# A change to a kernel

A Trainium2 kernel in raw Bass. Each change is traced through the code before it is run; then its result is given, and at the end why.

## The inputs

From the reference program:

~~~python
D_MODEL = 2048
BATCH = 1
SEQ = 256
DEPTH = 2
HEAD_DIM = 128
D_MIX = D_MODEL
A_VDIM = 2 * HEAD_DIM
A_HEADS = (D_MIX // 2) // A_VDIM
B_HEADS = (D_MIX // 4) // HEAD_DIM
C_HEADS = (D_MIX // 4) // HEAD_DIM
IDX_HEADS = 16
IDX_DIM = 128
D_FF = 4 * D_MODEL
N_BUCKETS = 32
MAX_DISTANCE = 128
N_BIAS_HEADS = A_HEADS + C_HEADS
TOPK_CAP = 256
Q_BLOCK = 128
ALPHA = (2 * DEPTH) ** 0.25
INIT_BETA = (8 * DEPTH) ** -0.25
LN_EPS = 1e-5
RMS_EPS = 1e-5
NEG_INF = -1e30
SPLIT_SIZES = [
    A_HEADS * 2 * HEAD_DIM,
    A_HEADS * 2 * HEAD_DIM,
    A_HEADS * A_VDIM,
    B_HEADS * HEAD_DIM,
    B_HEADS * HEAD_DIM,
    B_HEADS * HEAD_DIM,
    C_HEADS * HEAD_DIM,
    C_HEADS * HEAD_DIM,
    C_HEADS * HEAD_DIM,
    IDX_HEADS * IDX_DIM,
    IDX_DIM,
    IDX_HEADS,
]
N_IN = sum(SPLIT_SIZES)
SPLIT_POINTS = [int(v) for v in np.cumsum(SPLIT_SIZES)[:-1]]
kernel_name = 'hybrid_diff_stickbreak_dsa_deepnorm'
_drawn_inputs = setup_inputs
def setup_inputs(seed: int = 0) -> dict:
    key = jax.random.key(seed)
    ks = jax.random.split(key, 16)
    f32 = jnp.float32
    x = jax.random.normal(ks[0], (BATCH, SEQ, D_MODEL), f32)
    w_in = jax.random.normal(ks[1], (DEPTH, D_MODEL, N_IN), f32) * D_MODEL ** -0.5
    w_out = jax.random.normal(ks[2], (DEPTH, D_MIX, D_MODEL), f32) * (D_MIX ** -0.5 * INIT_BETA)
    lam_vecs = jax.random.normal(ks[3], (DEPTH, 4, HEAD_DIM), f32) * 0.1
    a_norm_g = 1.0 + 0.02 * jax.random.normal(ks[4], (DEPTH, A_VDIM), f32)
    b_norm_g = 1.0 + 0.02 * jax.random.normal(ks[5], (DEPTH, B_HEADS * HEAD_DIM), f32)
    c_norm_g = 1.0 + 0.02 * jax.random.normal(ks[6], (DEPTH, C_HEADS * HEAD_DIM), f32)
    idx_k_norm_g = 1.0 + 0.02 * jax.random.normal(ks[7], (DEPTH, IDX_DIM), f32)
    idx_k_norm_b = 0.02 * jax.random.normal(ks[8], (DEPTH, IDX_DIM), f32)
    ln1_g = 1.0 + 0.02 * jax.random.normal(ks[9], (DEPTH, D_MODEL), f32)
    ln1_b = 0.02 * jax.random.normal(ks[10], (DEPTH, D_MODEL), f32)
    w_up = jax.random.normal(ks[11], (DEPTH, D_MODEL, D_FF), f32) * D_MODEL ** -0.5
    w_down = jax.random.normal(ks[12], (DEPTH, D_FF, D_MODEL), f32) * (D_FF ** -0.5 * INIT_BETA)
    ln2_g = 1.0 + 0.02 * jax.random.normal(ks[13], (DEPTH, D_MODEL), f32)
    ln2_b = 0.02 * jax.random.normal(ks[14], (DEPTH, D_MODEL), f32)
    rel_bias = 0.2 * jax.random.normal(ks[15], (N_BUCKETS, N_BIAS_HEADS), f32)
    return {'x': x, 'w_in': w_in, 'w_out': w_out, 'lam_vecs': lam_vecs,
            'a_norm_g': a_norm_g, 'b_norm_g': b_norm_g, 'c_norm_g': c_norm_g,
            'idx_k_norm_g': idx_k_norm_g, 'idx_k_norm_b': idx_k_norm_b,
            'ln1_g': ln1_g, 'ln1_b': ln1_b, 'w_up': w_up, 'w_down': w_down,
            'ln2_g': ln2_g, 'ln2_b': ln2_b, 'rel_bias': rel_bias}
def setup_inputs(seed=0):
    import zlib
    import numpy as np
    out = dict(_drawn_inputs(seed))
    spreads = {}
    factors = {'a_norm_g': 7.092, 'b_norm_g': 7.67, 'c_norm_g': 6.163, 'idx_k_norm_b': 2.836}
    for name, (base, spread) in spreads.items():
        noise = np.random.default_rng([zlib.crc32(name.encode()), seed]).standard_normal(out[name].shape)
        drawn = base * np.exp(spread * noise) if base else spread * noise
        out[name] = __import__('jax').numpy.asarray(drawn.astype(out[name].dtype))
    for name, factor in factors.items():
        out[name] = (out[name] * factor).astype(out[name].dtype)
    return out
~~~

## The kernel

This version passes the check below. Parts that the changes do not touch are left out, as marked.

~~~python
import math
from contextlib import ExitStack
import concourse.bass as bass
import numpy as np
from concourse import mybir
F32 = mybir.dt.float32
F32R = mybir.dt.float32r
ALU = mybir.AluOpType
ACT = mybir.ActivationFunctionType
AX_X = mybir.AxisListType.X
P = 128
LN_EPS = 1e-5
RMS_EPS = 1e-5
NEG_INF = -1e30
TAKEN = -3e38
N_BUCKETS = 32
MAX_DISTANCE = 128
IDX_HEADS = 16
TOPK_CAP = 256
COLS = 512
PAIR = 2
RING = 4
ACT_STEPS_L = 21
DVE_STEPS_L = 152
WARM = 22
AHEAD = 2
def bucket_of(dist):
    half = N_BUCKETS // 2
    if dist < half:
        return max(dist, 0)
    f = np.float32
    large = half + int(f(np.log(f(dist) / f(half))) / f(math.log(MAX_DISTANCE / half)) * f(N_BUCKETS - half))
    return min(large, N_BUCKETS - 1)
def build(nc, x, w_in, w_out, lam_vecs, a_norm_g, b_norm_g, c_norm_g, idx_k_norm_g, idx_k_norm_b,
          ln1_g, ln1_b, w_up, w_down, ln2_g, ln2_b, rel_bias, out):
    _, SEQ, D = x.shape
    DEPTH, _, N_IN = w_in.shape
    D_FF = w_up.shape[2]
    HD = lam_vecs.shape[2]
    N_BIAS = rel_bias.shape[1]
    A_HEADS = D // 2 // (2 * HD)
    TOP_K = min(TOPK_CAP, SEQ // 4)
    SCALE = HD ** -0.5
    IDX_SCALE = IDX_HEADS ** -0.5 * HD ** -0.5
    ALPHA = (2 * DEPTH) ** 0.25
    LAM_INIT = [0.8 - 0.6 * math.exp(-0.3 * layer) for layer in range(DEPTH)]
    KT = D // P
    UNITS = KT // PAIR
    TT = SEQ // P
    HC = COLS // P
    LOAD = 4
    LOADS = KT // LOAD
# ... lines 53 to 55 left out
    A_Q, A_K, A_V, B_Q, B_K, B_V, C_Q, C_K, C_V, I_Q, I_K, I_W, END = at_
    assert END == N_IN
    KW = END - I_K
    GROUPS = [("C", C_Q, C_K, C_V), ("A", A_Q, A_K, A_V),
              ("A", A_Q + COLS, A_K + COLS, A_V + COLS), ("B", B_Q, B_K, B_V)]
    MIX_ROWS = [3 * D // 4 // P, 0, D // 4 // P, D // 2 // P]
    IDX_CHUNKS = IDX_HEADS // HC
    PROJ = [("token", I_K, KW)] + [("feature", I_Q + i * COLS, COLS) for i in range(IDX_CHUNKS)]
    FIRST = len(PROJ)
    for _, q0, k0, v0 in GROUPS:
        PROJ += [("feature", q0, COLS), ("feature", k0, COLS), ("token", v0, COLS)]
    N_PROJ = len(PROJ)
    N_OUT = D // COLS
    OUT0 = N_PROJ
    MLP0 = OUT0 + N_OUT
    QUARTERS = D_FF // D
    UPS = D // COLS
    Q_CHUNKS = UPS + N_OUT
    CHUNKS = MLP0 + QUARTERS * Q_CHUNKS
    KIND = [k for k, _, _ in PROJ] + ["token"] * N_OUT + ["feature"] * UPS + ["token"] * N_OUT + ["feature"]
    WIDTH = [w for _, _, w in PROJ] + [COLS] * (len(KIND) - N_PROJ)
# ... lines 77 to 85 left out
    U_Q = [USES[MLP0 + Q_CHUNKS][b] - USES[MLP0][b] for b in range(HC)]
    U_L = [USES[MLP0][b] + QUARTERS * U_Q[b] for b in range(HC)]
    assert BANKS[MLP0 + Q_CHUNKS] == BANKS[MLP0]
    FEATS = [sum(1 for k in KIND[:c] if k == "feature") for c in range(len(KIND))]
    F_Q, F_L = UPS, FEATS[MLP0] + QUARTERS * UPS
    UNIT_L, UNIT_Q = CHUNKS * UNITS, Q_CHUNKS * UNITS
    FREE_L, FREE_Q = CHUNKS * (UNITS - 1), Q_CHUNKS * (UNITS - 1)
    G = len(GROUPS)
    B_L = G * TT + QUARTERS * KT
    B_Q_ = KT
    T_L = 2 * TT * LOADS
    H_T = TT * LOADS
    N_SOFT = (G - 1) * TT
    with ExitStack() as ctx:
        def sb(name, shape, dt=F32):
            return ctx.enter_context(nc.sbuf_tensor(name, shape, dt))
        def sem(name):
            return ctx.enter_context(nc.semaphore(name))
# ... lines 104 to 142 left out
        pw = ctx.enter_context(nc.psum_tensor("pw", [P, HC, COLS], F32))
        pa = ctx.enter_context(nc.psum_tensor("pa", [P, HC, COLS], F32))
        skew = nc.dram_tensor("skew", [P * N_BIAS, 3 * P], F32, kind="Internal").ap()
        g_a, g_b, g_c = gains[:, 0:2 * HD], gains[:, 256:768], gains[:, 768:1280]
        g_ik, b_ik = gains[:, 1280:1408], gains[:, 1408:1536]
        s_all = work[:, 0:1536]
# ... lines 149 to 151 left out
        mid = work[:, 1536:3072]
# ... lines 153 to 182 left out
        idx_relu = sem("idx_relu")
        idx_added = sem("idx_added")
        scores_ps = sem("scores_ps")
        logits_ready = sem("logits_ready")
        exp_done = sem("exp_done")
        diff_ready = sem("diff_ready")
        pt_ps = sem("pt_ps")
        pt_sb = sem("pt_sb")
        z_ps = sem("z_ps")
        z_sb = sem("z_sb")
        log1p_done = sem("log1p_done")
        keep_ready = sem("keep_ready")
        after_ps = sem("after_ps")
        log_a = sem("log_a")
        a_exp = sem("a_exp")
        a_masked = sem("a_masked")
        o_ps = sem("o_ps")
        rows_scaled = sem("rows_scaled")
        rms_seed = sem("rms_seed")
# ... lines 202 to 217 left out
        dve_step = sem("dve_step")
        act_step = sem("act_step")
        stored = sem("stored")
        passed = sem("passed")
        N_CONSTS = 4
        class Now:
            def __init__(self):
                self.layer, self.quarter = 0, 0
            def value(self, n, per_layer, per_quarter=0):
                v = self.layer * per_layer
                if per_quarter and not (isinstance(self.quarter, int) and self.quarter == 0):
                    v = v + self.quarter * per_quarter
                return v + n
        class Steps:
            def __init__(self, eng, now, semaphore, per_layer):
                self.eng, self.now, self.sem, self.per_layer = eng, now, semaphore, per_layer
                self.n = self.setup = 0
            def did(self, ins):
                ins.then_inc(self.sem, 1)
                self.n += 1
            def wait(self):
                self.eng.wait_ge(self.sem, self.setup + self.now.value(self.n, self.per_layer))
        def apart(eng):
            eng.sem_inc(passed, 1)
# ... lines 242 to 244 left out
        def _(sp):
# ... lines 246 to 250 left out
            def load(c, s, src):
                sp.wait_ge(lo_ready, now.value(c * UNITS + LOAD // PAIR * (s + 1), UNIT_L, UNIT_Q))
                apart(sp)
                nc.sync.dma_start(raw[:, LOAD * s:LOAD * (s + 1), 0:WIDTH[c]], src).then_inc(landed[s], 16)
# ... lines 255 to 287 left out
            def mask(dst, cols, compare, base, mult, step_, fill, init):
                nonlocal n_step
                nc.gpsimd.memset(dst, init).then_inc(pool_step, 1)
                n_step += 1
                pool.wait_ge(pool_step, n_step)
                return nc.gpsimd.affine_select(out=dst, in_=dst, compare_op=compare, fill=fill, base=base,
                                               pattern=[[step_, cols]], channel_multiplier=mult)
# ... lines 295 to 324 left out
            def load_ln(g, b):
                for dst, src in ((ln_g, g), (ln_b, b)):
                    nc.gpsimd.dma_start(dst, src[bass.ds(now.layer, 1), :].broadcast_to([P, D])).then_inc(ln_landed, 16)
            def scale_y(n):
                pool.wait_ge(xt_ps, now.value(n * H_T, T_L))
                apart(pool)
                nc.gpsimd.tensor_scalar(y[:], y[:], ALPHA, 1.0, ALU.mult, ALU.mult).then_inc(y_scaled, 1)
            def add_offset(norm, tiles):
                for j in range(LOADS):
                    cols = slice(j * COLS, (j + 1) * COLS)
                    for t in tiles:
                        pool.wait_ge(gained, now.value((norm - 1) * H_T + TT * j + t + 1, T_L))
                        apart(pool)
                        nc.gpsimd.tensor_tensor(y[:, t, cols], y[:, t, cols], ln_b[:, cols], ALU.add).then_inc(x_ready[t], 1)
# ... lines 339 to 354 left out
        def _(pe):
# ... lines 356 to 395 left out
            def turn_x(norm, j):
                for t in range(TT):
                    n = TT * j + t
                    pe.wait_ge(x_ready[t], now.value(norm * LOADS + j + 1, 2 * LOADS))
                    if n >= HC:
                        pe.wait_ge(a_ready, now.value(norm * H_T + n - HC + 1, T_L))
                    for i in range(HC):
                        last = nc.tensor.transpose(pa[:, n % HC, i * P:(i + 1) * P],
                                                   y[:, t, (HC * j + i) * P:(HC * j + i + 1) * P], ident[:])
                    last.then_inc(xt_ps, 1)
            def keep_warm():
                for _ in range(WARM):
                    nc.tensor.matmul(pa[:, HC - 1, 0:P], ident[:], ident[:], start=True, stop=True)
            def taken(c):
                b = BANKS[c][-1]
                pe.wait_ge(bank_free[b], now.value(USES[c][b] + 2, U_L[b]))
            def turn_k_idx():
                pe.wait_ge(kidx_ready, now.value(1, 1))
                for t in range(TT):
                    last = nc.tensor.transpose(pa[:, 3, t * P:(t + 1) * P], ikw[:, t, 0:HD], ident[:])
                last.then_inc(kidx_ps, 1)
            def row_products(keys, done):
                for h in range(HC):
                    last = nc.tensor.matmul(pa[:, 0, h * P:(h + 1) * P], q_t[:, h, 0:P], keys(h)[:, 0:P], start=True, stop=True)
                last.then_inc(done, 1)
                for h in range(HC):
                    last = nc.tensor.matmul(pa[:, 1 + h // 2, h % 2 * SEQ:(h % 2 + 1) * SEQ], q_t[:, h, P:SEQ], keys(h),
                                            start=True, stop=True)
                last.then_inc(done, 1)
            def index_logits(i):
                taken(1 + i)
                if i == 0:
                    pe.wait_ge(kidx_sb, now.value(1, 1))
                else:
                    pe.wait_ge(idx_relu, now.value(TT * i, TT * IDX_CHUNKS))
                row_products(lambda h: k_idx_t[:], idx_ps)
# ... lines 432 to 447 left out
            def log_after():
                pe.wait_ge(keep_ready, now.value(1, 1))
                keep1 = top[:, 1024:1536].rearrange("p (h t) -> p h t", h=HC)
                for b in range(2):
                    nc.tensor.matmul(pa[:, b, :], later[:], top[:, b * COLS:(b + 1) * COLS], start=True, stop=False)
                    nc.tensor.matmul(pa[:, b, :].rearrange("p (h t) -> p h t", h=2)[:, :, P:SEQ], ones[:],
                                     keep1[:, 2 * b:2 * b + 2, :], start=False, stop=True)
                nc.tensor.matmul(pa[:, 2, :], later[:], top[:, 1024:1536], start=True, stop=True).then_inc(after_ps, 1)
            def turn_probs(g):
                heads = HC if GROUPS[g][0] == "C" else 2
                for t in range(TT):
                    if GROUPS[g][0] == "C":
                        pe.wait_ge(exp_done, now.value(TT * g + t + 1, N_SOFT))
                        src = (S0, S1)[t]
                    else:
                        pe.wait_ge(diff_ready, now.value(TT * (g - 1) + t + 1, 2 * TT))
                        src = (pd0, pd1)[t]
                    for i in range(heads * (t + 1)):
                        h, kt = divmod(i, t + 1)
                        last = nc.tensor.transpose(pa[:, t + i // HC, i % HC * P:(i % HC + 1) * P],
                                                   src[:, h, kt * P:(kt + 1) * P], ident[:])
                    last.then_inc(pt_ps, 1)
            def attend(g):
                kind = GROUPS[g][0]
                heads, width = (2, 2 * HD) if kind == "A" else (HC, HD)
                taken(FIRST + 3 * g + 2)
                if kind == "B":
                    pe.wait_ge(a_masked, now.value(1, 1))
                    a0 = mid[:, 0:1024].rearrange("p (h t) -> p h t", h=HC)
                    a1 = mid[:, 1024:1536].rearrange("p (h t) -> p h t", h=HC)
                for t in range(TT):
                    if kind != "B":
                        pe.wait_ge(pt_sb, now.value(TT * g + t + 1, N_SOFT))
                    for h in range(heads):
                        for kt in range(t + 1):
                            if kind == "B":
                                p_t = a0[:, h, t * P:(t + 1) * P] if kt == 0 else a1[:, h, :]
                            else:
                                o = heads * P * t + (h * (t + 1) + kt) * P
                                p_t = mid[:, o:o + P]
                            last = nc.tensor.matmul(pa[:, t, h * width:(h + 1) * width], p_t,
                                                    v_r[:, kt, h * width:(h + 1) * width], start=(kt == 0), stop=(kt == t))
                    last.then_inc(o_ps, 1)
            def turn_rows(g):
                for t in range(TT):
                    pe.wait_ge(rows_ready, now.value(TT * g + t + 1, TT * G))
                    for i in range(HC):
                        last = nc.tensor.transpose(pa[:, 2 + t, i * P:(i + 1) * P], rows[:, t, i * P:(i + 1) * P], ident[:])
                    last.then_inc(ot_ps, 1)
            with pe.Fori(0, DEPTH) as layer:
# ... lines 498 to 500 left out
                for c in range(MLP0):
                    for u in range(UNITS):
# ... lines 503 to 516 left out
                        for g in range(G):
                            v = FIRST + 3 * g + 2
                            kind = GROUPS[g][0]
                            if (c, u) == (v, 1):
                                scores(g)
                            if kind == "B" and (c, u) == (v, 6):
                                log_after()
                            if kind != "B" and (c, u) == (v + 1, 0):
                                turn_probs(g)
                            if (c, u) == (v + 1, 2):
                                attend(g)
                            if (c, u) == (v + 1, 5):
                                turn_rows(g)
                def mlp(first_quarter):
                    for j in range(Q_CHUNKS):
                        for u in range(UNITS):
                            if j < UPS:
                                if first_quarter and j == 0 and u % 2 == 0:
                                    pe.wait_ge(a_ready, now.value(H_T + u + 2, T_L))
                                feature_unit(MLP0 + j, u)
                                if first_quarter and j == 0 and u < 2:
                                    turn_x(1, u + 2)
                                continue
                            if j == UPS:
                                pe.wait_ge(b_ready, now.value(G * TT + PAIR * (u + 1), B_L, B_Q_))
                            token_unit(MLP0 + j, u, act_b)
# ... lines 543 to 552 left out
        def _(act):
            now = Now()
            steps = Steps(act, now, act_step, ACT_STEPS_L)
            nc.scalar.preload_act_table_set("natural_log_exp_and_others")
            def split_hi(c, u):
                slot, width = u % RING * PAIR, WIDTH[c]
                if u % (LOAD // PAIR) == 0:
                    act.wait_ge(landed[u * PAIR // LOAD], now.value(16 * (c + 1), 16 * CHUNKS, 16 * Q_CHUNKS))
                if u != RING - 1:
                    n = c * (UNITS - 1) + u + (UNITS - RING if u >= RING else UNITS - RING) + 1 if u < RING \
                        else (c + 1) * (UNITS - 1) + u - RING + 1
                    act.wait_ge(unit_free, now.value(n, FREE_L, FREE_Q))
                else:
                    b = BANKS[c - 1 if c > 0 else MLP0 + Q_CHUNKS - 1][-1]
                    act.wait_ge(bank_full[b], now.value(USES[c][b] + 1, U_L[b], U_Q[b]))
                nc.scalar.activation(w_hi[:, slot:slot + PAIR, 0:width], raw[:, PAIR * u:PAIR * (u + 1), 0:width], ACT.Copy) \
                    .then_inc(hi_ready, 1)
            def copy_halves(c):
                for n, b in enumerate(BANKS[c]):
                    act.wait_ge(bank_full[b], now.value(USES[c][b] + 2, U_L[b], U_Q[b]))
                    nc.scalar.activation(half[:, n, :], pw[:, b, SEQ:2 * SEQ], ACT.Copy).then_inc(half_copied, 1)
            def hidden_hi(c):
                for n in range(HC):
                    act.wait_ge(hid_ready, now.value(HC * (c - MLP0) + n + 1, HC * UPS * QUARTERS, HC * UPS))
                    nc.scalar.activation(act_b[:, HC * (c - MLP0) + n, 0, :], hidden[:, n, :], ACT.Copy).then_inc(b_hi, 1)
            def take_x(norm, j):
                for t in range(TT):
                    n = TT * j + t
                    act.wait_ge(xt_ps, now.value(norm * H_T + n + 1, T_L))
                    nc.scalar.activation(act_a[:, HC * j:HC * (j + 1), 0, t * P:(t + 1) * P],
                                         pa[:, n % HC, :].rearrange("p (i t) -> p i t", i=HC), ACT.Copy).then_inc(a_hi, 1)
            def power(src, n, scale):
                steps.did(nc.scalar.activation(seed_ln[:, 0:n], src, ACT.Ln, bias=eps[:], scale=scale))
                steps.wait()
                return nc.scalar.activation(seed[:, 0:n], seed_ln[:, 0:n], ACT.Exp, scale=-0.5)
            def index_relu(i):
                for t in range(TT):
                    act.wait_ge(idx_ps, now.value(TT * i + t + 1, TT * IDX_CHUNKS))
                    if i > 0:
                        act.wait_ge(idx_added, now.value(TT * (i - 1) + t + 1, TT * IDX_CHUNKS))
                    lo, hi = (0, 1) if t == 0 else (1, 3)
                    nc.scalar.activation(s_all[:, lo * COLS:hi * COLS], pa[:, lo:hi, :].rearrange("p b n -> p (b n)"), ACT.Relu) \
                        .then_inc(idx_relu, 1)
            def exps(g, t):
                act.wait_ge(logits_ready, now.value(TT * g + t + 1, N_SOFT))
                s = (S0, S1)[t]
                for h in range(HC):
                    last = nc.scalar.activation(s[:, h, :], s[:, h, :], ACT.Exp, bias=neg_max[:, t, h:h + 1],
                                                accum_out=denom[:, t, h:h + 1])
                last.then_inc(exp_done, 1)
            def copy_probs(g):
                heads = HC if GROUPS[g][0] == "C" else 2
                for t in range(TT):
                    act.wait_ge(pt_ps, now.value(TT * g + t + 1, N_SOFT))
                    n = heads * P * (t + 1)
                    o = heads * P * t
                    nc.scalar.activation(mid[:, o:o + n], pa[:, t:HC, :].rearrange("p b n -> p (b n)")[:, 0:n], ACT.Copy) \
                        .then_inc(pt_sb, 1)
            def stick_abs():
                act.wait_ge(z_ps, now.value(1, 1))
                nc.scalar.activation(s_all, pa[:, 0:3, :].rearrange("p b n -> p (b n)"), ACT.Copy, scale=SCALE).then_inc(z_sb, 1)
                act.wait_ge(z_sb, now.value(1, 1))
                steps.did(nc.scalar.activation(mid, s_all, ACT.Abs))
            def stick_log1p():
                steps.wait()
                steps.did(nc.scalar.activation(mid, mid, ACT.Exp, scale=-1.0))
                steps.wait()
                nc.scalar.activation(mid, mid, ACT.Ln, bias=1.0).then_inc(log1p_done, 1)
            def stick_exp():
                act.wait_ge(log_a, now.value(1, 1))
                nc.scalar.activation(mid, mid, ACT.Exp).then_inc(a_exp, 1)
            def square_sums(g):
                kind = GROUPS[g][0]
                for t in range(TT):
                    act.wait_ge(o_ps, now.value(TT * g + t + 1, TT * G))
                    if kind == "C":
                        act.wait_ge(rows_scaled, now.value(t + 1, TT))
                    for h in range(2 if kind == "A" else 1):
                        w = COLS // 2 if kind == "A" else COLS
                        src = (rows if kind == "C" else pa)[:, t, h * w:(h + 1) * w]
                        steps.did(nc.scalar.activation(junk[:, t * COLS + h * w:t * COLS + (h + 1) * w], src, ACT.Square,
                                                       accum_out=sumsq[:, 2 * t + h:2 * t + h + 1]))
                steps.wait()
                if kind == "A":
                    power(sumsq[:, 0:4], 4, 1.0 / (2 * HD)).then_inc(rms_seed, 1)
                else:
                    power(sumsq[:, 0:4:2], 2, 1.0 / COLS).then_inc(rms_seed, 1)
            def take_rows(g):
                for t in range(TT):
                    act.wait_ge(ot_ps, now.value(TT * g + t + 1, TT * G))
                    nc.scalar.activation(act_b[:, HC * g:HC * (g + 1), 0, t * P:(t + 1) * P],
                                         pa[:, 2 + t, :].rearrange("p (i t) -> p i t", i=HC), ACT.Copy).then_inc(b_hi, 1)
            def norm_seed(n):
                act.wait_ge(var_ready, now.value(n + 1, 3))
                power(mv[:, :, 1], TT, 1.0).then_inc(ln_seed, 1)
            def centre(norm, j):
                act.wait_ge(rstd_ready, now.value(norm, 2))
                for t in range(TT):
                    piece = y[:, t, j * COLS:(j + 1) * COLS]
                    nc.scalar.activation(piece, piece, ACT.Identity, bias=nmr[:, t:t + 1], scale=rstd[:, t:t + 1]) \
                        .then_inc(centred, 1)
            for j in range(LOADS // 2, LOADS):
                nc.scalar.dma_start(y[:, :, j * COLS:(j + 1) * COLS], x_v[:, :, j * COLS:(j + 1) * COLS]).then_inc(x_landed[j], 16)
            with act.Fori(0, DEPTH) as layer:
# ... lines 657 to 661 left out
                for c in range(MLP0):
                    for u in range(UNITS):
# ... lines 664 to 670 left out
                        if (c, u) == (2, 0):
                            act.wait_ge(kidx_ps, now.value(1, 1))
                            nc.scalar.activation(k_idx_t[:], pa[:, 3, 0:SEQ], ACT.Copy).then_inc(kidx_sb, 1)
                        if (c, u) == (2, 1):
                            act.wait_ge(lam_sum, now.value(1, 1))
                            nc.scalar.activation(lam[:], lam[:], ACT.Exp).then_inc(lam_exp, 1)
                        if 2 <= c < 2 + IDX_CHUNKS and u == 5:
                            if c == 2:
                                act.wait_ge(bias_ready, 1)
                            index_relu(c - 2)
                        for g in range(G):
# ... lines 682 to 685 left out
                                if (c, u) == (v, 7):
                                    exps(g, 1)
                                if (c, u) == (v + 1, 4):
                                    copy_probs(g)
                            else:
                                if (c, u) == (v, 5):
                                    stick_abs()
                                if (c, u) == (v, 6):
                                    stick_log1p()
                                if (c, u) == (v + 1, 2):
                                    stick_exp()
                            if (c, u) == (v + 1, 6):
                                square_sums(g)
                            if (c, u) == (v + 2, 0):
                                take_rows(g)
                for u in range(AHEAD):
                    split_hi(MLP0, u)
                norm_seed(1)
                for j in range(LOADS):
                    centre(1, j)
                    if j > 0:
                        take_x(1, j - 1)
                take_x(1, LOADS - 1)
                def mlp(last_quarter):
                    for j in range(Q_CHUNKS):
                        c = MLP0 + j
                        for u in range(AHEAD, UNITS):
                            split_hi(c, u)
                        if not (last_quarter and j == Q_CHUNKS - 1):
                            for u in range(AHEAD):
                                split_hi(c + 1, u)
                        if j < UPS:
                            copy_halves(c)
                            hidden_hi(c)
                with act.Fori(0, QUARTERS - 1) as quarter:
                    now.quarter = quarter
                    mlp(False)
                now.quarter = QUARTERS - 1
                mlp(True)
# ... lines 725 to 730 left out
        def _(dve):
            now = Now()
            steps = Steps(dve, now, dve_step, DVE_STEPS_L)
            V = nc.vector
            def did(ins):
                steps.did(ins)
            dve.sem_inc(lo_ready, UNITS)
            for b in range(HC):
                dve.sem_inc(bank_free[b], 1)
            def split_lo(c, u):
                slot, width = u % RING * PAIR, WIDTH[c]
                dve.wait_ge(hi_ready, now.value(c * UNITS + u + 1, UNIT_L, UNIT_Q))
                V.tensor_tensor(w_lo[:, slot:slot + PAIR, 0:width], raw[:, PAIR * u:PAIR * (u + 1), 0:width],
                                w_hi[:, slot:slot + PAIR, 0:width].bitcast(F32), ALU.subtract).then_inc(lo_ready, 1)
            def full(c, b):
                dve.wait_ge(bank_full[b], now.value(USES[c][b] + 2, U_L[b], U_Q[b]))
            def add_halves(c, dst):
                for n, b in enumerate(BANKS[c]):
                    dve.wait_ge(half_copied, now.value(HC * FEATS[c] + n + 1, HC * F_L, HC * F_Q))
                    V.tensor_tensor(dst[:, n, :], pw[:, b, 0:SEQ], half[:, n, :], ALU.add).then_inc(bank_free[b], 1)
            def take_values(c):
                for t in range(TT):
                    full(c, BANKS[c][t])
                    V.tensor_copy(v_r[:, t, :], pw[:, BANKS[c][t], :]).then_inc(bank_free[BANKS[c][t]], 1)
            def take_hidden(c):
                for n, b in enumerate(BANKS[c]):
                    dve.wait_ge(half_copied, now.value(HC * FEATS[c] + n + 1, HC * F_L, HC * F_Q))
                    V.tensor_tensor(hidden[:, n, :], pw[:, b, 0:SEQ], half[:, n, :], ALU.add).then_inc(bank_free[b], 1)
                    dve.wait_ge(bank_free[b], now.value(USES[c][b] + 2, U_L[b], U_Q[b]))
                    V.scalar_tensor_tensor(out=hidden[:, n, :], in0=hidden[:, n, :], scalar=0.0, in1=hidden[:, n, :],
                                           op0=ALU.max, op1=ALU.mult).then_inc(hid_ready, 1)
                for n in range(HC):
                    k = HC * (c - MLP0) + n
                    dve.wait_ge(b_hi, now.value(G * TT + k + 1, B_L, B_Q_))
                    V.tensor_tensor(act_b[:, k, 1, :], hidden[:, n, :], act_b[:, k, 0, :].bitcast(F32), ALU.subtract) \
                        .then_inc(b_ready, 1)
            def add_to_y(c, n, with_stats):
                for t in range(TT):
                    b = BANKS[c][t]
                    full(c, b)
                    piece = y[:, t, n * COLS:(n + 1) * COLS]
                    V.tensor_tensor(piece, piece, pw[:, b, :], ALU.add).then_inc(bank_free[b], 1)
                    if with_stats:
                        dve.wait_ge(bank_free[b], now.value(USES[c][b] + 2, U_L[b], U_Q[b]))
                        did(V.bn_stats(stats[:, t, n, :], piece))
            def take_x_lo(norm, j):
                for t in range(TT):
                    n = TT * j + t
                    dve.wait_ge(a_hi, now.value(norm * H_T + n + 1, T_L))
                    V.tensor_tensor(act_a[:, HC * j:HC * (j + 1), 1, t * P:(t + 1) * P],
                                    pa[:, n % HC, :].rearrange("p (i t) -> p i t", i=HC),
                                    act_a[:, HC * j:HC * (j + 1), 0, t * P:(t + 1) * P].bitcast(F32), ALU.subtract) \
                        .then_inc(a_ready, 1)
            def refine(src, n, scale, eps_value):
                did(V.tensor_scalar(var[:, 0:n], src, scale, eps_value, ALU.mult, ALU.add))
                did(V.tensor_tensor(step[:, 0:n], seed[:, 0:n], seed[:, 0:n], ALU.mult))
                steps.wait()
                did(V.tensor_tensor(step[:, 0:n], step[:, 0:n], var[:, 0:n], ALU.mult))
                steps.wait()
                did(V.tensor_scalar(step[:, 0:n], step[:, 0:n], -0.5, 1.5, ALU.mult, ALU.add))
                steps.wait()
                did(V.tensor_tensor(rstd[:, 0:n], step[:, 0:n], seed[:, 0:n], ALU.mult))
                steps.wait()
            def aggregate(norm):
                steps.wait()
                apart(dve)
                for t in range(TT):
                    last = V.bn_aggr(mv[:, t, :], stats[:, t, :, :].rearrange("p a b -> p (a b)"))
                last.then_inc(var_ready, 1)
                dve.wait_ge(ln_seed, now.value(norm + 1, 3))
                refine(mv[:, :, 1], TT, 1.0, LN_EPS)
                V.scalar_tensor_tensor(out=nmr[:], in0=mv[:, :, 0], scalar=-1.0, in1=rstd[:, 0:TT],
                                       op0=ALU.mult, op1=ALU.mult).then_inc(rstd_ready, 1)
                dve.wait_ge(ln_landed, now.value(32 * norm, 64))
            def gain(norm, j):
                cols = slice(j * COLS, (j + 1) * COLS)
                for t in range(TT):
                    dve.wait_ge(centred, now.value((norm - 1) * H_T + TT * j + t + 1, T_L))
                    V.tensor_tensor(y[:, t, cols], y[:, t, cols], ln_g[:, cols], ALU.mult).then_inc(gained, 1)
                    if norm == 2 and t == 1:
                        dve.wait_ge(gained, now.value((norm - 1) * H_T + TT * j + t + 1, T_L))
                        V.tensor_tensor(y[:, t, cols], y[:, t, cols], ln_b[:, cols], ALU.add).then_inc(x_ready[t], 1)
            def lambda_sums():
                dve.wait_ge(lam_landed, now.value(16, 16))
                did(V.tensor_tensor(lam_products, lam_pairs[:, :, 0, :], lam_pairs[:, :, 1, :], ALU.mult))
                steps.wait()
                V.tensor_reduce(lam[:], lam_products, AX_X, ALU.add).then_inc(lam_sum, 1)
            def lambda_value():
                dve.wait_ge(lam_exp, now.value(1, 1))
                did(V.tensor_scalar(neg_lam[:], lam[:, 1:2], lam[:, 0:1], neg_init[:, bass.ds(now.layer, 1)],
                                    ALU.subtract, ALU.add))
            def take_ikw():
                for t in range(TT):
                    full(0, BANKS[0][t])
                    V.tensor_copy(ikw[:, t, :], pw[:, BANKS[0][t], 0:KW]).then_inc(bank_free[BANKS[0][t]], 1)
                    dve.wait_ge(bank_free[BANKS[0][t]], now.value(USES[0][BANKS[0][t]] + 2, U_L[BANKS[0][t]]))
                    did(V.bn_stats(stats[:, t, 0, :], ikw[:, t, 0:HD]))
                steps.wait()
                apart(dve)
                for t in range(TT):
                    last = V.bn_aggr(mv[:, t, :], stats[:, t, 0, :])
                last.then_inc(var_ready, 1)
# ... lines 833 to 865 left out
            def top_k_round():
                for t in range(TT):
                    did(V.max(best[:, t, :], score_t[t]))
                steps.wait()
                apart(dve)
                for t in range(TT):
                    did(V.match_replace(score_t[t], best[:, t, :], score_t[t], TAKEN))
                steps.wait()
            def penalty():
                did(V.tensor_scalar(score[:], score[:], TAKEN / 2, NEG_INF, ALU.is_gt, ALU.mult))
                steps.wait()
            def logits(g, t):
                kind = GROUPS[g][0]
# ... lines 879 to 884 left out
                if kind == "C":
                    did(V.scalar_tensor_tensor(out=s, in0=ps, scalar=SCALE, in1=bias[:, A_HEADS:A_HEADS + HC, first:SEQ],
                                               op0=ALU.mult, op1=ALU.add))
                    steps.wait()
                    did(V.tensor_tensor(s, s, score_t[t].unsqueeze(1).broadcast_to([P, HC, n]), ALU.add))
                else:
                    for h in range(2):
                        did(V.scalar_tensor_tensor(
                            out=s[:, 2 * h:2 * h + 2, :], in0=ps[:, 2 * h:2 * h + 2, :], scalar=SCALE,
                            in1=bias[:, 2 * (g - 1) + h:2 * (g - 1) + h + 1, first:SEQ].broadcast_to([P, 2, n]),
                            op0=ALU.mult, op1=ALU.add))
                steps.wait()
                V.tensor_reduce(neg_max[:, t, :], s, AX_X, ALU.max, negate=True).then_inc(logits_ready, 1)
            def difference(g, t):
                dve.wait_ge(exp_done, now.value(TT * g + t + 1, N_SOFT))
                did(V.reciprocal(r_den[:, t, :], denom[:, t, :]))
                steps.wait()
                did(V.tensor_scalar(r_den[:, t, 1:HC:2], r_den[:, t, 1:HC:2], neg_lam[:], None, ALU.mult))
                s, pd = (S0, S1)[t], (pd0, pd1)[t]
                for h in range(2):
                    did(V.tensor_scalar(pd[:, h, :], s[:, 2 * h, :], r_den[:, t, 2 * h:2 * h + 1], None, ALU.mult))
                steps.wait()
                for h in range(2):
                    last = V.scalar_tensor_tensor(out=pd[:, h, :], in0=s[:, 2 * h + 1, :], scalar=r_den[:, t, 2 * h + 1:2 * h + 2],
                                                  in1=pd[:, h, :], op0=ALU.mult, op1=ALU.add)
                last.then_inc(diff_ready, 1)
            def scale_rows(g):
                did(V.reciprocal(r_den[:].rearrange("p t h -> p (t h)"), denom[:].rearrange("p t h -> p (t h)")))
                steps.wait()
                for t in range(TT):
                    dve.wait_ge(o_ps, now.value(TT * g + t + 1, TT * G))
                    V.tensor_tensor(rows[:, t, :].rearrange("p (h d) -> p h d", h=HC),
                                    pa[:, t, :].rearrange("p (h d) -> p h d", h=HC),
                                    r_den[:, t, :].unsqueeze(2).broadcast_to([P, HC, HD]), ALU.mult).then_inc(rows_scaled, 1)
            def finish_rows(g):
                kind = GROUPS[g][0]
                dve.wait_ge(rms_seed, now.value(g + 1, G))
                if kind == "A":
                    refine(sumsq[:, 0:4], 4, 1.0 / (2 * HD), RMS_EPS)
                    did(V.tensor_scalar(rstd[:, 0:4], rstd[:, 0:4], one_less[:, bass.ds(now.layer, 1)], None, ALU.mult))
                    steps.wait()
                else:
                    refine(sumsq[:, 0:4:2], 2, 1.0 / COLS, RMS_EPS)
                for t in range(TT):
                    parts = 2 if kind == "A" else 1
                    w = COLS // parts
                    for h in range(parts):
                        src = (rows if kind == "C" else pa)[:, t, h * w:(h + 1) * w]
                        gain = {"A": g_a, "B": g_b, "C": g_c}[kind]
                        last = V.scalar_tensor_tensor(out=rows[:, t, h * w:(h + 1) * w], in0=src,
                                                      scalar=rstd[:, parts * t + h:parts * t + h + 1], in1=gain,
                                                      op0=ALU.mult, op1=ALU.mult)
                    last.then_inc(rows_ready, 1)
            def take_rows_lo(g):
                for t in range(TT):
                    dve.wait_ge(b_hi, now.value(TT * g + t + 1, B_L))
                    V.tensor_tensor(act_b[:, HC * g:HC * (g + 1), 1, t * P:(t + 1) * P],
                                    pa[:, 2 + t, :].rearrange("p (i t) -> p i t", i=HC),
                                    act_b[:, HC * g:HC * (g + 1), 0, t * P:(t + 1) * P].bitcast(F32), ALU.subtract) \
                        .then_inc(b_ready, 1)
            diag0 = slice(0, P)
            def stick_logs():
                dve.wait_ge(log1p_done, now.value(1, 1))
                did(V.scalar_tensor_tensor(out=top, in0=s_all, scalar=0.0, in1=mid, op0=ALU.max, op1=ALU.add))
                did(V.scalar_tensor_tensor(out=mid, in0=s_all, scalar=0.0, in1=mid, op0=ALU.min, op1=ALU.subtract))
                steps.wait()
                mask_later(top).then_inc(keep_ready, 1)
            def mask_later(buf):
                d0 = buf[:, 0:1024].rearrange("p (h t) -> p h t", h=HC)[:, :, diag0]
                d1 = buf[:, 1024:1536].rearrange("p (h t) -> p h t", h=HC)
                m = below[:].unsqueeze(1).broadcast_to([P, HC, P])
                did(V.tensor_tensor(d0, d0, m, ALU.mult))
                return V.tensor_tensor(d1, d1, m, ALU.mult)
            def stick_log_a():
                dve.wait_ge(after_ps, now.value(1, 1))
                V.tensor_tensor(mid, mid, pa[:, 0:3, :].rearrange("p b n -> p (b n)"), ALU.subtract).then_inc(log_a, 1)
            def stick_mask():
                dve.wait_ge(a_exp, now.value(1, 1))
                mask_later(mid).then_inc(a_masked, 1)
            setup = 0
            def setup_did(ins):
                nonlocal setup
                ins.then_inc(dve_step, 1)
                setup += 1
                dve.wait_ge(dve_step, setup)
# ... lines 970 to 974 left out
            steps.setup = setup
            dve.wait_ge(consts, N_CONSTS)
            with dve.Fori(0, DEPTH) as layer:
                now.layer = layer
                for c in range(MLP0):
                    for u in range(UNITS):
                        if c == 0 and u < LOADS:
                            take_x_lo(0, u)
                        split_lo(c, u)
                        if u == AHEAD - 1 and c > 0:
                            if c == 1:
                                take_ikw()
                            elif KIND[c - 1] == "feature":
                                first = FIRST <= c - 1 and (c - 1 - FIRST) % 3 == 1
                                add_halves(c - 1, k_t if first else q_t)
                            elif c - 1 < OUT0:
                                take_values(c - 1)
                            else:
                                if c - 1 == OUT0:
# ... lines 994 to 1008 left out
                        for g in range(G):
# ... lines 1010 to 1015 left out
                                    logits(g, 1)
                            if kind == "A":
                                if (c, u) == (v, 7):
                                    difference(g, 0)
                                if (c, u) == (v + 1, 0):
                                    difference(g, 1)
                            if kind == "C" and (c, u) == (v + 1, 6):
                                scale_rows(g)
                            if kind == "B":
                                if (c, u) == (v, 7):
                                    stick_logs()
                                if (c, u) == (v + 1, 2):
                                    stick_log_a()
                                if (c, u) == (v + 1, 3):
                                    stick_mask()
                            if (c, u) == (v + 1, 7):
                                finish_rows(g)
                            if (c, u) == (v + 2, 0):
                                take_rows_lo(g)
                for u in range(AHEAD):
                    split_lo(MLP0, u)
                add_to_y(MLP0 - 1, N_OUT - 1, True)
                aggregate(1)
                for j in range(LOADS):
                    gain(1, j)
                    if j > 0:
                        take_x_lo(1, j - 1)
                take_x_lo(1, LOADS - 1)
                def mlp(last_quarter):
                    for j in range(Q_CHUNKS):
                        c = MLP0 + j
                        for u in range(AHEAD, UNITS):
                            split_lo(c, u)
                        if not (last_quarter and j == Q_CHUNKS - 1):
                            for u in range(AHEAD):
                                split_lo(c + 1, u)
                        if j < UPS:
                            take_hidden(c)
                        else:
                            if j == UPS:
                                dve.wait_ge(y_scaled, now.value(2, 2))
                            add_to_y(c, j - UPS, last_quarter)
                with dve.Fori(0, QUARTERS - 1) as quarter:
                    now.quarter = quarter
# ... lines 1060 to 1067 left out
_INS = ['x', 'w_in', 'w_out', 'lam_vecs', 'a_norm_g', 'b_norm_g', 'c_norm_g', 'idx_k_norm_g', 'idx_k_norm_b',
        'ln1_g', 'ln1_b', 'w_up', 'w_down', 'ln2_g', 'ln2_b', 'rel_bias']
def kernel(**inputs):
# ... lines 1071 to 1076 left out
    for name in _INS:
        a = _np.ascontiguousarray(inputs[name])
        arrays[f"in_{name}_dram"] = a
        args.append(nc.dram_tensor(f"in_{name}_dram", a.shape, _mybir.dt.from_np(a.dtype), kind="ExternalInput").ap())
    shape = inputs['x'].shape
    args.append(nc.dram_tensor("out_0_dram", shape, _mybir.dt.from_np(_np.dtype('float32')), kind="ExternalOutput").ap())
# ... lines 1083 to 1086 left out
~~~

## The check

Each version is built for the chip and then run in the instruction-level simulator with its race detector on. The run must end, and the outputs must be finite and agree with the reference within bounds. A version can fail by a data race, a semaphore race, a deadlock, NaN or inf, wrong values, a read of memory that it has not written, or a refusal by the build. The simulator fills memory that was never written with NaN and refuses most reads of bytes that still belong to an earlier tile.

## Change 1, to the kernel above

~~~diff
--- before.py
+++ after.py
@@ -20,8 +20,9 @@
 COLS = 512
 PAIR = 2
 RING = 4
-ACT_STEPS_L = 21
-DVE_STEPS_L = 152
+ACT_STEPS_L = 20
+DVE_STEPS_L = 153
+AHEAD_Q = 3
 WARM = 22
 AHEAD = 2
 def bucket_of(dist):
@@ -189,7 +190,7 @@
         pt_ps = sem("pt_ps")
         pt_sb = sem("pt_sb")
         z_ps = sem("z_ps")
-        z_sb = sem("z_sb")
+        z_abs = sem("z_abs")
         log1p_done = sem("log1p_done")
         keep_ready = sem("keep_ready")
         after_ps = sem("after_ps")
@@ -525,7 +526,7 @@
                                 turn_probs(g)
                             if (c, u) == (v + 1, 2):
                                 attend(g)
-                            if (c, u) == (v + 1, 5):
+                            if (c, u) == (v + 1, 4):
                                 turn_rows(g)
                 def mlp(first_quarter):
                     for j in range(Q_CHUNKS):
@@ -610,11 +611,9 @@
                         .then_inc(pt_sb, 1)
             def stick_abs():
                 act.wait_ge(z_ps, now.value(1, 1))
-                nc.scalar.activation(s_all, pa[:, 0:3, :].rearrange("p b n -> p (b n)"), ACT.Copy, scale=SCALE).then_inc(z_sb, 1)
-                act.wait_ge(z_sb, now.value(1, 1))
-                steps.did(nc.scalar.activation(mid, s_all, ACT.Abs))
+                nc.scalar.activation(mid, pa[:, 0:3, :].rearrange("p b n -> p (b n)"), ACT.Abs, scale=SCALE).then_inc(z_abs, 1)
             def stick_log1p():
-                steps.wait()
+                act.wait_ge(z_abs, now.value(1, 1))
                 steps.did(nc.scalar.activation(mid, mid, ACT.Exp, scale=-1.0))
                 steps.wait()
                 nc.scalar.activation(mid, mid, ACT.Ln, bias=1.0).then_inc(log1p_done, 1)
@@ -692,7 +691,7 @@
                                     stick_abs()
                                 if (c, u) == (v, 6):
                                     stick_log1p()
-                                if (c, u) == (v + 1, 2):
+                                if (c, u) == (v + 1, 1):
                                     stick_exp()
                             if (c, u) == (v + 1, 6):
                                 square_sums(g)
@@ -705,14 +704,15 @@
                     centre(1, j)
                     if j > 0:
                         take_x(1, j - 1)
+                split_hi(MLP0, AHEAD)
                 take_x(1, LOADS - 1)
                 def mlp(last_quarter):
                     for j in range(Q_CHUNKS):
                         c = MLP0 + j
-                        for u in range(AHEAD, UNITS):
+                        for u in range(AHEAD_Q if j == 0 else AHEAD, UNITS):
                             split_hi(c, u)
                         if not (last_quarter and j == Q_CHUNKS - 1):
-                            for u in range(AHEAD):
+                            for u in range(AHEAD_Q if j == Q_CHUNKS - 1 else AHEAD):
                                 split_hi(c + 1, u)
                         if j < UPS:
                             copy_halves(c)
@@ -943,8 +943,12 @@
                                     act_b[:, HC * g:HC * (g + 1), 0, t * P:(t + 1) * P].bitcast(F32), ALU.subtract) \
                         .then_inc(b_ready, 1)
             diag0 = slice(0, P)
+            def stick_scale():
+                dve.wait_ge(z_abs, now.value(1, 1))
+                did(V.tensor_scalar(s_all, pa[:, 0:3, :].rearrange("p b n -> p (b n)"), SCALE, None, ALU.mult))
             def stick_logs():
                 dve.wait_ge(log1p_done, now.value(1, 1))
+                steps.wait()
                 did(V.scalar_tensor_tensor(out=top, in0=s_all, scalar=0.0, in1=mid, op0=ALU.max, op1=ALU.add))
                 did(V.scalar_tensor_tensor(out=mid, in0=s_all, scalar=0.0, in1=mid, op0=ALU.min, op1=ALU.subtract))
                 steps.wait()
@@ -981,6 +985,8 @@
                         if c == 0 and u < LOADS:
                             take_x_lo(0, u)
                         split_lo(c, u)
+                        if (c, u) == (OUT0, 1):
+                            stick_log_a()
                         if u == AHEAD - 1 and c > 0:
                             if c == 1:
                                 take_ikw()
@@ -1022,13 +1028,13 @@
                             if kind == "C" and (c, u) == (v + 1, 6):
                                 scale_rows(g)
                             if kind == "B":
+                                if (c, u) == (v, 5):
+                                    stick_scale()
                                 if (c, u) == (v, 7):
                                     stick_logs()
                                 if (c, u) == (v + 1, 2):
-                                    stick_log_a()
-                                if (c, u) == (v + 1, 3):
                                     stick_mask()
-                            if (c, u) == (v + 1, 7):
+                            if (c, u) == (v + 1, 6):
                                 finish_rows(g)
                             if (c, u) == (v + 2, 0):
                                 take_rows_lo(g)
@@ -1040,14 +1046,15 @@
                     gain(1, j)
                     if j > 0:
                         take_x_lo(1, j - 1)
+                split_lo(MLP0, AHEAD)
                 take_x_lo(1, LOADS - 1)
                 def mlp(last_quarter):
                     for j in range(Q_CHUNKS):
                         c = MLP0 + j
-                        for u in range(AHEAD, UNITS):
+                        for u in range(AHEAD_Q if j == 0 else AHEAD, UNITS):
                             split_lo(c, u)
                         if not (last_quarter and j == Q_CHUNKS - 1):
-                            for u in range(AHEAD):
+                            for u in range(AHEAD_Q if j == Q_CHUNKS - 1 else AHEAD):
                                 split_lo(c + 1, u)
                         if j < UPS:
                             take_hidden(c)
~~~

### Trace

1. The diff, hunk by hunk.
 - `ACT_STEPS_L` 21 to 20, `DVE_STEPS_L` 152 to 153, new `AHEAD_Q = 3`.
 - Semaphore `z_sb` becomes `z_abs`.
 - PE: `turn_rows(g)` moves from unit 5 to unit 4 of chunk v+1 (`pa` banks 2 and 3).
 - ACT: `stick_abs` becomes one Abs from `pa` banks 0 to 2 into `mid`; `stick_log1p` waits `z_abs` instead of a step.
 - ACT: `stick_exp` moves to (v+1, 1).
 - ACT: `split_hi(MLP0, 2)` goes before `take_x(1, 3)`, and the quarter loop bounds change.
 - DVE: new `stick_scale` (`pa` to `s_all`) at (v, 5), and a step wait in `stick_logs`.
 - DVE: `stick_log_a` to (OUT0, 1), `stick_mask` to (v+1, 2), `finish_rows` to (v+1, 6).
 - DVE: `split_lo` bounds mirror `split_hi`.

2. Numbers. KT=16, UNITS=8, TT=2, HC=4, LOADS=4. PROJ has 1+4+12=17 entries, so FIRST=5, OUT0=17, MLP0=21, Q_CHUNKS=8. The v of the groups is 7, 10, 13, 16. For kind B, v=16 and v+1=17=OUT0, so the literal `(OUT0, 1)` is (v+1, 1).

3. Step counters. ACT loses one `steps.did` (the Abs) and no other, so 21-1=20. DVE gains one `did` in `stick_scale`, so 152+1=153. Both constants agree, and the second layer's offsets stay right.

4. Who waits for the new Abs? `stick_abs` ends in `.then_inc(z_abs, 1)`, one increment per layer. ACT waits `now.value(1, 1)` before its Exp reads `mid`, and DVE waits the same value in `stick_scale`. The read-after-write on ACT is therefore covered by a completion semaphore. The value is right: SCALE is positive, and Abs(SCALE*z) equals Abs of the scaled copy. No `z_sb` remains in the printed lines.

5. Can ACT and DVE collide on `pa` banks 0 to 2? The Trainium skill's PSUM page makes even read against read on one bank a collision. ACT's read has completed when `z_abs` rises, and only then does DVE read. The later ACT stick work, `stick_log1p`, touches only `mid`. PE's next printed write to those banks is `log_after`, which waits `keep_ready`; that increment follows the `steps.wait()` in `stick_logs`, whose count includes the `stick_scale` step. `keep_warm` uses bank 3 only. The banks are ordered on both sides.

6. Who used `s_all` before DVE writes it? `S0`/`S1` are presumably views of `work` (their definition is left out). Their readers are ACT exps, DVE, and PE transposes for group C; group A's `pd0`/`pd1` are also read by PE. PE's `scores(3)` at (16,1) comes after `turn_probs(2)` at (14,0), and ACT waited `pt_ps` in `copy_probs(2)` before reaching `stick_abs`. The `z_abs` wait therefore puts DVE after all of them, and also after any ACT write through `junk`.
 After that, `stick_logs` reads `s_all` behind `steps.wait()`, which is needed because the VectorE page says the pipeline drain does not make a same-engine read-after-write safe. The new wait covers exactly that step.

7. Operand form. `V.tensor_scalar(s_all, pa..., SCALE, None, ALU.mult)` has the argument shape of the existing `r_den` scalings. It has one PSUM tensor input with fp32 output in SBUF. The three-bank view is the one `stick_log_a` already reads on VectorE. Legal.

8. Can the stick chain deadlock?
 - DVE at (16,5) waits `z_abs`. ACT at (16,5) first needs hi unit 5, which needs PE unit (16,1), then `z_ps` from `scores` at (16,1). `scores` is partly left out; the printed DVE call `add_halves(15, ...)` is at (16,1), before DVE reaches unit 5.
 - PE stops at (16,6) for `keep_ready`. DVE `stick_logs` at (16,7) needs lo(16,7), and hi(16,7) needs unit_free of (16,3). `log1p_done` comes from ACT (16,6). This closes.
 - ACT at (17,1) waits `log_a`. hi(17,0) and hi(17,1) need units (16,4) and (16,5), both issued before `log_after`. DVE at (17,1) does `split_lo(17,1)` and then waits `after_ps`, which PE gives without further input.
 - DVE then runs `take_values(16)`, needing unit (16,7). PE proceeds to it after `log_after`. `stick_mask` at (17,2) needs lo(17,2), and hi(17,2) comes from ACT after `stick_exp`, with PE unit (16,6) free.
 - PE `attend(3)` at (17,2) needs `taken(16)` and `a_masked`, both delivered above. No cycle.

9. Data order of that chain. `stick_log_a` reads `mid` after the `steps.wait()` in `stick_logs`; `stick_exp` waits `log_a`; `stick_mask` waits `a_exp`; PE waits `a_masked` before overwriting `pa` bank 0, which `stick_log_a` read earlier. Moving the calls by a unit weakens none of these.

10. Does `turn_rows` at unit 4 with `finish_rows` at unit 6 hang? PE at (v+1,4) waits `rows_ready`. DVE at (v+1,6) needs hi(v+1,6): `unit_free` of (v+1)*7+7+3, that is PE unit (v+1,2), issued earlier. ACT `square_sums` at (v+1,6) has the same need plus `o_ps` from `attend` at unit 2. For kind C, `square_sums` also waits `rows_scaled`; `scale_rows` is at (v+1,6) too, and its `if` stands before the `finish_rows` one, so it is issued first. For A, `attend` waits `pt_sb` from ACT (v+1,4), which needs unit (v+1,0).
 For chunk 17, the B rows reach `act_b` at (18,0): hi(18,0) needs unit (17,4), still ahead of the last units, which consume them. The wait on `b_ready` for that chunk is left out, but its producers have moved no later.

11. Are banks 2 and 3 free at unit 4? `copy_probs` reads at most banks 1 and 2, and `attend` waited `pt_sb`. `rows_ready` also lies after all of it. For B, `stick_log_a` has finished reading. Free.

12. The prefetch. `split_hi(21, 2)` waits `landed[1]` at 16*22 and `unit_free` at 21*7+7, which is PE unit (20,6), the last occupant of slot 4. SP's load of segment 1 waits lo units (20,2) and (20,3). Neither depends on norm 1. ACT places it after `take_x(1,2)`, which needs `turn_x(1,2)` after `feature_unit(21,0)`; that unit needs lo unit 0 and `a_ready` 8+2, both earlier. DVE mirrors: after `take_x_lo(1,2)`.

13. Is any unit skipped or done twice? Quarter 0, j=0: units 0, 1, 2 are done, and the loop starts at 3. j=1 to 7: two done ahead, loop from 2. At j=7 three units of chunk 29 are done, and the next quarter's j=0 starts at 3. In the last quarter j=7 does none, and the next layer starts from chunk 0. `hi_ready` for (29,2) is 29*8+3, the same number as unit 2 of the next quarter. ACT and DVE agree.

14. Does the third unit at a quarter's end block? hi(29,2) waits unit (28,6) at 29*7+7. PE needs lo(28,6), already issued on DVE, and banks freed by adds issued before. DVE's wait for hi(29,2) precedes `add_to_y(28)`, but PE's unit (28,6) does not need that add. Only unit 3 waits `bank_full`, and it stays in the next iteration. `w_lo` slot reuse follows through `hi_ready`.

15. Weighing. No fault was found. The riskiest new access is DVE's write of `s_all` from `pa`; it is closed by `dve.wait_ge(z_abs, now.value(1, 1))` before and by the `steps.wait()` in `stick_logs` after. What remains is the left-out code. Forecast: the version passes.

Verdict before the run: it passes the check (chance of passing: 88 in 100).

### Result

The version passed the check.

## Why change 1 passed

A near version failed with a data race:

~~~text
PsumBankConflict: PSUM bank conflict (core 0): Activation READ(pa) and the earlier DVE READ(pa) both use PSUM bank 4, partitions 0-31, and nothing orders them: the earlier instruction is DVE instruction #367 and engine Activation is only synchronized with DVE instructions through #362.
[cut]
~~~

From that version to this one:

~~~diff
--- before.py
+++ after.py
@@ -21,5 +21,5 @@
 PAIR = 2
 RING = 4
-ACT_STEPS_L = 21
+ACT_STEPS_L = 20
 DVE_STEPS_L = 153
 AHEAD_Q = 3
@@ -191,4 +191,5 @@
         pt_sb = sem("pt_sb")
         z_ps = sem("z_ps")
+        z_abs = sem("z_abs")
         log1p_done = sem("log1p_done")
         keep_ready = sem("keep_ready")
@@ -611,7 +612,7 @@
             def stick_abs():
                 act.wait_ge(z_ps, now.value(1, 1))
-                steps.did(nc.scalar.activation(mid, pa[:, 0:3, :].rearrange("p b n -> p (b n)"), ACT.Abs, scale=SCALE))
+                nc.scalar.activation(mid, pa[:, 0:3, :].rearrange("p b n -> p (b n)"), ACT.Abs, scale=SCALE).then_inc(z_abs, 1)
             def stick_log1p():
-                steps.wait()
+                act.wait_ge(z_abs, now.value(1, 1))
                 steps.did(nc.scalar.activation(mid, mid, ACT.Exp, scale=-1.0))
                 steps.wait()
@@ -944,5 +945,5 @@
             diag0 = slice(0, P)
             def stick_scale():
-                dve.wait_ge(z_ps, now.value(1, 1))
+                dve.wait_ge(z_abs, now.value(1, 1))
                 did(V.tensor_scalar(s_all, pa[:, 0:3, :].rearrange("p b n -> p (b n)"), SCALE, None, ALU.mult))
             def stick_logs():
~~~

The easiest place to break is group B, where ScalarE and VectorE now both read `pa` banks 0 to 2: the Abs in `stick_abs` and the scaling in `stick_scale`. The passing version chains them. The Abs ends in `.then_inc(z_abs, 1)`, and `stick_scale` opens with `dve.wait_ge(z_abs, now.value(1, 1))`, so VectorE's read starts after ScalarE's has completed. ACT's Exp waits the same semaphore before it rereads `mid`.

The near version let `stick_scale` wait `z_ps`, the semaphore ACT also waits, so both engines could read as soon as PE had finished. Its run reports an Activation READ and a DVE READ of `pa` on bank 4 with nothing ordering them. The message does not name the pair beyond DVE instruction #367; those two are likely, because the diff changes only their ordering. Bank 4 would be `pa` bank 0 if `pw` takes the first four banks.

The deciding rule is on the Trainium skill's PSUM page: two engines on one bank and quadrant collide, reads against reads included. It reports ScalarE reads against VectorE reads raising the error on trn2. The message agrees. PE's next write to these banks is held by `keep_ready`, which follows the `steps.wait()` covering `stick_scale`.

The trace in hindsight. The forecast was right. Step 5 decided it: it named the read-against-read rule and closed it with the `z_abs` increment and wait; step 4 counted that semaphore.

Step 11 is false in "`copy_probs` reads at most banks 1 and 2": for kind C it reads bank 0 at t=0 and banks 1 and 2 at t=1, so banks 0 to 2. Its conclusion about banks 2 and 3 stands, through `pt_sb`.

Steps 6, 8 and 10 leaned on left-out lines: the views of `work`, `scores`, and the `b_ready` wait. The pass settles those doubts for the simulator.

To carry over. When a change makes ScalarE and VectorE both read one PSUM result, check that one engine's read waits for the other's completion; a shared wait on the matmul's semaphore does not order them, and two reads of one bank and quadrant collide.
